# A change to a kernel

A Trainium2 kernel in Tile. Each change is traced through the code before it is run; then its result is given, and at the end why.

## The inputs

From the reference program:

~~~python
D_MODEL = 1024
BATCH = 1
SEQ = 256
DEPTH = 2
HEAD_DIM = 64
N_HEADS_MOBA = 6
N_HEADS_MLA = 4
N_HEADS_FOX = 6
MOBA_BLOCK = 256
MOBA_TOPK = 3
MOBA_Q_BLOCK = 32
Q_BLOCK = 128
MLA_Q_RANK = 256
MLA_KV_RANK = 128
MLA_NOPE_DIM = 64
MLA_ROPE_DIM = 32
MLA_V_DIM = 64
MLA_QK_DIM = MLA_NOPE_DIM + MLA_ROPE_DIM
ROPE_THETA = 10000.0
T5_BUCKETS = 32
T5_MAX_DIST = 1024
D_FF = 2816
CONV_WIDTH = 3
NORM_EPS = 1e-6
NEG_INF = -1e30
W_MOBA = N_HEADS_MOBA * HEAD_DIM
W_MLA = N_HEADS_MLA * MLA_V_DIM
W_FOX = N_HEADS_FOX * HEAD_DIM
MIX_WIDTH = W_MOBA + W_MLA + W_FOX
PROJ_SIZES = (W_MOBA, W_MOBA, W_MOBA, MLA_Q_RANK, MLA_KV_RANK, MLA_ROPE_DIM, W_FOX, W_FOX, W_FOX, N_HEADS_FOX)
PROJ_COLS = sum(PROJ_SIZES)
kernel_name = "hymba_moba_mla_fox_convffn"
_drawn_inputs = setup_inputs
def setup_inputs(seed: int = 0) -> dict:
    key = jax.random.key(seed)
    ks = jax.random.split(key, 20)
    f32 = jnp.float32
    def nrm(k, shape, fan_in):
        return jax.random.normal(k, shape, f32) * (fan_in ** -0.5)
    def gain(k, shape):
        return 1.0 + 0.1 * jax.random.normal(k, shape, f32)
    L = DEPTH
    return {
        "x": jax.random.normal(ks[0], (BATCH, SEQ, D_MODEL), f32),
        "rel_bias": 0.5 * jax.random.normal(ks[1], (T5_BUCKETS, N_HEADS_MOBA), f32),
        "ln_mix_pre": gain(ks[2], (L, D_MODEL)),
        "ln_mix_post": gain(ks[3], (L, D_MODEL)),
        "ln_ffn_pre": gain(ks[4], (L, D_MODEL)),
        "ln_ffn_post": gain(ks[5], (L, D_MODEL)),
        "w_in": nrm(ks[6], (L, D_MODEL, PROJ_COLS), D_MODEL),
        "b_f": 2.0 + 0.5 * jax.random.normal(ks[7], (L, N_HEADS_FOX), f32),
        "q_norm": gain(ks[8], (L, MLA_Q_RANK)),
        "kv_norm": gain(ks[9], (L, MLA_KV_RANK)),
        "w_uq": nrm(ks[10], (L, MLA_Q_RANK, N_HEADS_MLA * MLA_QK_DIM), MLA_Q_RANK),
        "w_ukv": nrm(ks[11], (L, MLA_KV_RANK, N_HEADS_MLA * (MLA_NOPE_DIM + MLA_V_DIM)), MLA_KV_RANK),
        "w_o": nrm(ks[12], (L, MIX_WIDTH, D_MODEL), MIX_WIDTH),
        "w_up": nrm(ks[13], (L, D_MODEL, 2 * D_FF), D_MODEL),
        "conv_w": nrm(ks[14], (L, CONV_WIDTH, 2 * D_FF), CONV_WIDTH),
        "conv_b": 0.01 * jax.random.normal(ks[15], (L, 2 * D_FF), f32),
        "w_down": nrm(ks[16], (L, D_FF, D_MODEL), D_FF),
    }
def setup_inputs(seed=0):
    import zlib
    import numpy as np
    out = dict(_drawn_inputs(seed))
    spreads = {}
    factors = {'conv_b': 4.448}
    for name, (base, spread) in spreads.items():
        noise = np.random.default_rng([zlib.crc32(name.encode()), seed]).standard_normal(out[name].shape)
        drawn = base * np.exp(spread * noise) if base else spread * noise
        out[name] = __import__('jax').numpy.asarray(drawn.astype(out[name].dtype))
    for name, factor in factors.items():
        out[name] = (out[name] * factor).astype(out[name].dtype)
    return out
~~~

## The kernel

This version passes the check below. Lines that stand in the diff are not repeated here, as marked.

~~~python
import math
from contextlib import ExitStack
import numpy as np
import concourse.bass as bass
import concourse.tile as tile
from concourse import mybir
from concourse._compat import with_exitstack
F32 = mybir.dt.float32
F32R = mybir.dt.float32r
AF = mybir.ActivationFunctionType
ALU = mybir.AluOpType
AX = mybir.AxisListType
D = 1024
S = 256
L = 2
HA, HB, HC = 6, 4, 6
# ... lines 17 to 22 stand in the diff
C_ID, C_U, C_J, C_M, C_R = 0, 128, 384, 512, 768
C_W = C_R + 2 * 96
def _consts():
    c = np.zeros((128, C_W), np.float32)
    p = np.arange(128)
    c[p, C_ID + p] = 1.0
    c[:, C_U:C_U + 128] = (p[:, None] <= p[None, :])
    c[:, C_U + 128:C_U + 256] = 1.0
    c[p, C_J + 127 - p] = 1.0
    j = np.arange(256)
    c[:, C_M:C_M + 256] = np.where(j[None, :] <= p[:, None] + 128, 0.0, NEG)
    inv = (np.float32(10000.0) ** (-np.arange(16, dtype=np.float32) / np.float32(16))).astype(np.float32)
    ang = np.arange(S, dtype=np.float32)[:, None] * inv[None, :]
    cos, sin = np.cos(ang).astype(np.float32), np.sin(ang).astype(np.float32)
    s = np.float32(QK ** -0.5)
    for t in range(2):
        r = slice(t * 128, (t + 1) * 128)
        tab = np.concatenate([cos[r], cos[r], sin[r], cos[r] * s, cos[r] * s, sin[r] * s], axis=1)
        c[:, C_R + t * 96:C_R + (t + 1) * 96] = tab
    n = np.arange(S)
    large = 16 + (np.log(np.maximum(n, 1).astype(np.float32) / np.float32(16))
                  / np.float32(math.log(64)) * np.float32(16)).astype(np.int32)
    bucket = np.where(n < 16, n, np.minimum(large, 31))
    oh = np.zeros((32, 256), np.float32)
    oh[bucket[255 - n], n] = 1.0
    return c, oh
@with_exitstack
def kernel_body(ctx: ExitStack, tc: tile.TileContext, x, rel_bias, ln_mix_pre, ln_mix_post,
                             ln_ffn_pre, ln_ffn_post, w_in, b_f, q_norm, kv_norm, w_uq, w_ukv, w_o,
                             w_up, conv_w, conv_b, w_down, cst_d, oh_d, out):
    nc = tc.nc
    pool = lambda n, b, **k: ctx.enter_context(tc.tile_pool(name=n, bufs=b, **k))
    const = pool("const", 1)
# ... lines 56 to 63 stand in the diff
    wk_p = pool("wkp", 4, space=bass.MemoryType.PSUM)
    drm = pool("drm", 1, space=bass.MemoryType.DRAM)
    def wk():
# ... lines 67 to 85 stand in the diff
    mask = cst[:, C_M:C_M + 256]
    mhalf = const.tile([128, 1], F32, name="mhalf")
    nc.vector.memset(mhalf, -0.5)
    epsb = const.tile([128, 1], F32, name="epsb")
    nc.vector.memset(epsb, EPS)
# ... lines 91 to 117 stand in the diff
    nxt = [0]
    def load_next():
        key, (src, shp) = slabs[nxt[0]]
        nxt[0] += 1
        n = int(np.prod(shp))
        st = stage.tile([128, 1024], F32, name="st")
        h = wpool.tile([128, 1024], F32R, name="wh")
        lo = wpool.tile([128, 1024], F32R, name="wl")
        def view(t):
            v = t[:, :n]
            return v if len(shp) == 1 else v.rearrange("p (a b) -> p a b", b=shp[-1])
        nc.sync.dma_start(view(st), src)
# ... lines 130 to 136 stand in the diff
        return loaded[key]
    def mm3(o, stat, mov, start, stop):
        nc.tensor.matmul(o, stat[0], mov[0], start=start, stop=False)
        nc.tensor.matmul(o, stat[0], mov[1], start=False, stop=False)
        nc.tensor.matmul(o, stat[1], mov[0], start=False, stop=stop)
    def split(src, dh, dl):
        nc.scalar.activation(dh, src, AF.Copy)
        nc.vector.tensor_tensor(dl, src, dh.bitcast(F32), op=ALU.subtract)
    def rstd(ms):
        r = small.tile([128, 1], F32, name="r")
# ... lines 147 to 164 stand in the diff
        ms = small.tile([128, 1], F32, name="ms")
# ... lines 166 to 252 stand in the diff
                r = rstd(ms)
# ... lines 254 to 268 stand in the diff
            nc.scalar.activation(e, az, AF.Exp, scale=-1.0)
            u = small.tile([128, 6], F32, name="u")
            nc.vector.tensor_scalar(u, e, 1.0, None, op0=ALU.add)
            lg = small.tile([128, 6], F32, name="lg")
            nc.scalar.activation(lg, u, AF.Ln)
            nc.vector.scalar_tensor_tensor(e, u, -1.0, e, op0=ALU.add, op1=ALU.subtract)
# ... lines 275 to 439 stand in the diff
                                         bias=cv[:, 132 + cj:133 + cj])
                for g in range(2):
                    cj = 22 * g + j
                    nc.vector.scalar_tensor_tensor(y[:, g, 1:], u[:, g, :S - 1], cv[:, 44 + cj:45 + cj],
                                                   y[:, g, 1:], op0=ALU.mult, op1=ALU.add)
                    nc.vector.scalar_tensor_tensor(y[:, g, 2:], u[:, g, :S - 2], cv[:, cj:cj + 1],
                                                   y[:, g, 2:], op0=ALU.mult, op1=ALU.add)
                ge = work.tile([128, S], F32, name="ge", tag="ns", bufs=3)
                nc.scalar.activation(ge, y[:, 0, :], AF.Gelu_apprx_tanh)
                hv = work.tile([128, S], F32, name="hv", tag="pr", bufs=3)
                nc.vector.tensor_tensor(hv, ge, y[:, 1, :], op=ALU.mult)
# ... lines 451 to 479 stand in the diff
def kernel(**inputs):
    import concourse.bacc as _bacc
    import concourse.tile as _tile
    from concourse.bass_utils import run_bass_kernel_spmd as _run
    nc = _bacc.Bacc("TRN2", target_bir_lowering=False, num_devices=1)
    arrays, args = {}, []
    cst, oh = _consts()
    data = {n: inputs[n] for n in _INS}
    data["cst"], data["oh"] = cst, oh
    for name, a in data.items():
        a = np.ascontiguousarray(np.asarray(a))
        arrays[f"in_{name}_dram"] = a
        args.append(nc.dram_tensor(f"in_{name}_dram", a.shape, mybir.dt.from_np(a.dtype), kind="ExternalInput").ap())
    for i, (shape, dtype) in enumerate(_OUTS):
        args.append(nc.dram_tensor(f"out_{i}_dram", shape, mybir.dt.from_np(np.dtype(dtype)),
                                   kind="ExternalOutput").ap())
    with _tile.TileContext(nc) as tc:
        kernel_body(tc, *args)
    r = _run(nc, [arrays], core_ids=[0])
    return r.results[0]["out_0_dram"]
~~~

## The check

Each version is built for the chip and then run in the instruction-level simulator with its race detector on. The run must end, and the outputs must be finite and agree with the reference within bounds. A version can fail by a data race, a semaphore race, a deadlock, NaN or inf, wrong values, a read of memory that it has not written, or a refusal by the build. The simulator fills memory that was never written with NaN and refuses most reads of bytes that still belong to an earlier tile. Tile gives a tile its slot at its first write; tiles of one tag take their slots in the order in which the code first writes them, while other ready work may be reordered; a deadlock over slots is found when the kernel is built.

## Change 1, to the kernel above

~~~diff
--- before.py
+++ after.py
@@ -17,6 +17,10 @@
 PCOLS = 2726
 FF = 2816
 NJ = FF // 128
+NI = NJ // 2
+AHEAD = 4
+LAG = 1
+SKEW = 4
 EPS = 1e-6
 NEG = -1e30
 QK = 96
@@ -56,8 +60,8 @@
     stage = pool("stage", 3)
     wpool = pool("wpool", 8)
     xtp = pool("xtp", 2)
+    q4 = pool("q4", 7)
     lay = pool("lay", 1)
-    big = pool("big", 1)
     work = pool("work", 2)
     small = pool("small", 4)
     acc_p = pool("accp", 2, space=bass.MemoryType.PSUM)
@@ -67,19 +71,22 @@
         return wk_p.tile([128, 512], F32, name="wk")
     def acc():
         return acc_p.tile([128, 2, 512], F32, name="acc")
+    def t2(shape, dt=F32):
+        return work.tile(shape, dt, name="t2", bufs=4)
     def bcast(ap, n):
         return bass.AP(tensor=ap.tensor, offset=ap.offset, ap=[[0, 128], [1, n]])
+    def tok(t):
+        return slice(t * 128, t * 128 + 128)
     xt = [const.tile([128, D], F32, name=f"x{t}") for t in range(2)]
     x_v = x.rearrange("b (t p) d -> (b t) p d", p=128)
-    nc.sync.dma_start(xt[0], x_v[0])
     cst = const.tile([128, C_W], F32, name="cst")
     def gain(ap):
         g = lay.tile([128, D], F32, name="gain", bufs=2)
         nc.sync.dma_start(g, bcast(ap, D))
         return g
+    nc.sync.dma_start(xt[0], x_v[0])
     g_pre = gain(ln_mix_pre[0])
     nc.sync.dma_start(cst, cst_d)
-    nc.sync.dma_start(xt[1], x_v[1])
     ident = cst[:, C_ID:C_ID + 128]
     umat = cst[:, C_U:C_U + 256]
     jmat = cst[:, C_J:C_J + 128]
@@ -91,27 +98,36 @@
     def plan():
         for l in range(L):
             wi = w_in[l].rearrange("(k p) c -> p k c", p=128)
-            for nm, c0, n in (("c", 1152, 416), ("f", 2336, 390), ("v", 768, 384)):
+            def nat_slabs(nm, c0, n):
                 for h in range(4):
                     yield (l, nm, h), (wi[:, 2 * h:2 * h + 2, c0:c0 + n], (2, n))
-            for nm, c0 in (("qa", 0), ("qc", 1568)):
+            def qk_slabs(nm, c0):
                 for i in range(6):
                     k = 4 * (i % 2)
                     yield (l, nm, i), (wi[:, k:k + 4, c0 + 256 * (i // 2):c0 + 256 * (i // 2) + 256], (4, 256))
-                if nm == "qa":
-                    yield (l, "uq", 0), (w_uq[l].rearrange("(k p) c -> p k c", p=128), (2, 384))
-                    yield (l, "uk", 0), (w_ukv[l], (512,))
+            yield from nat_slabs("c", 1152, 416)
+            yield from nat_slabs("v", 768, 384)
+            qa_ = list(qk_slabs("qa", 0))
+            yield from qa_[:2]
+            yield (l, "uq", 0), (w_uq[l].rearrange("(k p) c -> p k c", p=128), (2, 384))
+            yield (l, "uk", 0), (w_ukv[l], (512,))
+            yield from qa_[2:]
+            yield from nat_slabs("f", 2336, 390)
+            yield from qk_slabs("qc", 1568)
             wo = w_o[l].rearrange("(k p) c -> k p c", p=128)
             for i in range(8):
                 yield (l, "o", i), (wo[i], (1024,))
             wu = w_up[l].rearrange("(k p) c -> p k c", p=128)
             wd = w_down[l].rearrange("(k p) c -> k p c", p=128)
-            for i in range(NJ // 2):
-                for nm, c0 in (("g", 0), ("u", FF)):
-                    for h in range(2):
-                        yield (l, nm, 2 * i + h), (wu[:, 4 * h:4 * h + 4, c0 + 256 * i:c0 + 256 * i + 256], (4, 256))
-                for a in range(2):
-                    yield (l, "d", 2 * i + a), (wd[2 * i + a], (1024,))
+            for i in range(NI + 1):
+                if i < NI:
+                    for nm, c0 in (("g", 0), ("u", FF)):
+                        for h in range(2):
+                            yield (l, nm, 2 * i + h), (wu[:, 4 * h:4 * h + 4, c0 + 256 * i:c0 + 256 * i + 256],
+                                                       (4, 256))
+                if i:
+                    for a in range(2):
+                        yield (l, "d", 2 * i - 2 + a), (wd[2 * i - 2 + a], (1024,))
     slabs = list(plan())
     index = {k: i for i, (k, _) in enumerate(slabs)}
     loaded = {}
@@ -130,7 +146,6 @@
         nc.scalar.activation(h[:, :n], st[:, :n], AF.Copy)
         nc.vector.tensor_tensor(lo[:, :n], st[:, :n], h[:, :n].bitcast(F32), op=ALU.subtract)
         loaded[key] = (view(h), view(lo))
-    AHEAD = 4
     def slab(key):
         while nxt[0] <= min(index[key] + AHEAD, len(slabs) - 1):
             load_next()
@@ -147,18 +162,19 @@
         nc.gpsimd.tensor_tensor(r, ms, epsb, op=ALU.add)
         nc.gpsimd.tensor_tensor(r, r, mhalf, op=ALU.pow)
         return r
-    def prenorm(t, g, xh, xl):
+    def prenorm(t, g):
         sq = work.tile([128, D], F32, name="scr")
         ms = small.tile([128, 1], F32, name="ms")
         nc.scalar.activation(sq, xt[t], AF.Square, scale=1.0 / 32, accum_out=ms)
         r = rstd(ms)
-        hn = sq
-        nc.vector.scalar_tensor_tensor(hn, xt[t], r, g, op0=ALU.mult, op1=ALU.mult)
+        nc.vector.scalar_tensor_tensor(sq, xt[t], r, g, op0=ALU.mult, op1=ALU.mult)
+        return sq
+    def to_feat(t, hn, xh, xl):
         for q in range(2):
             ps = wk().rearrange("p (c f) -> p c f", c=4)
             for c in range(4):
                 nc.tensor.transpose(ps[:, c, :], hn[:, (4 * q + c) * 128:(4 * q + c + 1) * 128], ident)
-            s = (slice(None), slice(4 * q, 4 * q + 4), slice(t * 128, t * 128 + 128))
+            s = (slice(None), slice(4 * q, 4 * q + 4), tok(t))
             split(ps, xh[s], xl[s])
     def postnorm(t, a, g):
         sq = work.tile([128, D], F32, name="scr")
@@ -166,87 +182,75 @@
         av = a.rearrange("p a b -> p (a b)")
         nc.scalar.activation(sq, av, AF.Square, scale=1.0 / 32, accum_out=ms)
         r = rstd(ms)
-        y = sq
-        nc.vector.scalar_tensor_tensor(y, av, r, g, op0=ALU.mult, op1=ALU.mult)
-        nc.vector.tensor_tensor(xt[t], xt[t], y, op=ALU.add)
-    def tok(t):
-        return slice(t * 128, t * 128 + 128)
+        nc.vector.scalar_tensor_tensor(sq, av, r, g, op0=ALU.mult, op1=ALU.mult)
+        nc.vector.tensor_tensor(xt[t], xt[t], sq, op=ALU.add)
     wbias = const.tile([128, HA, S], F32, name="wbias")
-    def make_bias():
-        oh = work.tile([32, 256 + HA], F32, name="oh", tag="t2", bufs=4)
+    hk = []
+    def bias_start():
+        oh = t2([32, 256 + HA])
         nc.sync.dma_start(oh[:, :256], oh_d)
         nc.sync.dma_start(oh[:, 256:], rel_bias)
         ps = wk()
         nc.tensor.matmul(ps[:HA, :256], oh[:, 256:], oh[:, :256], start=True, stop=True)
-        rr = work.tile([HA, 384], F32, name="rr", tag="t2", bufs=4)
+        rr = t2([HA, 384])
         nc.vector.memset(rr[:, 256:], NEG)
         nc.vector.tensor_copy(rr[:, :256], ps[:HA, :256])
         sd = drm.tile([HA, 384], F32, name="sd")
         nc.sync.dma_start(sd, rr)
-        hk = xtp.tile([128, HA, S], F32, name="hk", tag="xh")
-        nc.sync.dma_start(hk, bass.AP(tensor=sd.tensor, offset=sd.offset, ap=[[1, 128], [384, HA], [1, S]]))
+        hk.append(xtp.tile([128, HA, S], F32, name="hk", tag="xh"))
+        nc.sync.dma_start(hk[0], bass.AP(tensor=sd.tensor, offset=sd.offset, ap=[[1, 128], [384, HA], [1, S]]))
+    def bias_end():
         for i in range(3):
             ps = wk()
-            nc.tensor.matmul(ps, jmat, hk[:, 2 * i:2 * i + 2, :].rearrange("p a b -> p (a b)"),
+            nc.tensor.matmul(ps, jmat, hk[0][:, 2 * i:2 * i + 2, :].rearrange("p a b -> p (a b)"),
                              start=True, stop=True)
             nc.scalar.activation(wbias[:, 2 * i:2 * i + 2, :].rearrange("p a b -> p (a b)"), ps, AF.Copy)
-    def attend(t, qT, kT, bias, vs, o):
-        n = 128 * (t + 1)
-        sc = wk()
-        nc.tensor.matmul(sc[:, :n], qT[:, tok(t)], kT[:, :n], start=True, stop=True)
-        ns = work.tile([128, S], F32, name="ns", bufs=3)
-        nm = small.tile([128, 1], F32, name="nm")
-        nc.vector.tensor_tensor_reduce(out=ns[:, :n], in0=sc[:, :n], in1=bias, scale=-1.0, scalar=3.0e38,
-                                       op0=ALU.add, op1=ALU.min, accum_out=nm)
-        pr = work.tile([128, S], F32, name="pr", bufs=3)
-        sm = small.tile([128, 1], F32, name="sm")
-        nc.scalar.activation(pr[:, :n], ns[:, :n], AF.Exp, scale=-1.0, bias=nm, accum_out=sm)
-        ri = small.tile([128, 1], F32, name="ri")
-        nc.vector.reciprocal(ri, sm)
-        nc.vector.tensor_scalar(pr[:, :n], pr[:, :n], ri, None, op0=ALU.mult)
-        pT = wk()
-        for kb in range(t + 1):
-            nc.tensor.transpose(pT[:, kb * 128:kb * 128 + 128], pr[:, kb * 128:kb * 128 + 128], ident)
-        pS = work.tile([128, S], F32, name="pS", bufs=3)
-        nc.scalar.activation(pS[:, :n], pT[:, :n], AF.Copy)
-        for kb in range(t + 1):
-            nc.tensor.matmul(o, vs[kb], pS[:, kb * 128:kb * 128 + 128], start=kb == 0, stop=kb == t)
+    out_v = out.rearrange("b (t p) d -> (b t) p d", p=128)
+    identr = const.tile([6, 6], F32R, name="identr")
+    nc.vector.tensor_copy(identr, ident[:6, :6])
+    pend = []
+    hn_next = [None, None]
     for l in range(L):
-        g_post = gain(ln_mix_post[l])
-        lc = lay.tile([128, 390], F32, name="lc", bufs=1)
-        nc.sync.dma_start(lc[:, :256], bcast(q_norm[l], 256))
-        nc.sync.dma_start(lc[:, 256:384], bcast(kv_norm[l], 128))
-        nc.sync.dma_start(lc[:, 384:390], bcast(b_f[l], 6))
+        lc = lay.tile([128, 390], F32, name="lc")
         xh = xtp.tile([128, 8, S], F32R, name="xh")
         xl = xtp.tile([128, 8, S], F32R, name="xl")
+        vs = [q4.tile([128, 1024], F32, name="q4") for _ in range(2)]
+        qs = [q4.tile([128, 4, S], F32, name="q4") for _ in range(2)]
+        def vtile(kind, t, h):
+            if kind == "a":
+                return vs[0][:, t * 384 + h * 64:t * 384 + h * 64 + 64]
+            if kind == "c":
+                return vs[1][:, t * 384 + h * 64:t * 384 + h * 64 + 64]
+            return vs[t][:, 768 + h * 64:768 + h * 64 + 64]
+        def feat(i):
+            return qs[i // 4][:, i % 4, :]
+        def nat_piece(ps, nm, t, n, h):
+            wh, wl = slab((l, nm, h))
+            for k in range(2):
+                kk = 2 * h + k
+                mm3(ps[:, :n], (xh[:, kk, tok(t)], xl[:, kk, tok(t)]), (wh[:, k, :], wl[:, k, :]),
+                    kk == 0, kk == 7)
         def nat(nm, t, n):
             ps = wk()
             for h in range(4):
-                wh, wl = slab((l, nm, h))
-                for k in range(2):
-                    kk = 2 * h + k
-                    mm3(ps[:, :n], (xh[:, kk, tok(t)], xl[:, kk, tok(t)]), (wh[:, k, :], wl[:, k, :]),
-                        kk == 0, kk == 7)
+                nat_piece(ps, nm, t, n, h)
             return ps
-        va = lay.tile([128, 2, 384], F32, name="va")
-        vc = lay.tile([128, 2, 384], F32, name="vc")
-        cT_ = big.tile([128, 2, 3, S], F32R, name="cT", tag="b6")
+        cT_ = lay.tile([128, 2, 3, S], F32R, name="cT", tag="b6")
         cT = [cT_[:, 0], cT_[:, 1]]
         kr = lay.tile([128, 2, 32], F32, name="kr")
         sp = lay.tile([128, 2, 6], F32, name="sp")
         def rope(dst, src, tab, nh):
             cs = tab[:, None, 0:32].to_broadcast([128, nh, 32])
             sn = tab[:, None, 32:48].to_broadcast([128, nh, 16])
-            a = work.tile([128, 2, nh, 32], F32, name=f"rp{nh}")
+            a = work.tile([128, 2, HB, 32], F32, name="rp", bufs=1)[:, :, :nh, :]
             nc.vector.tensor_tensor(a[:, 1, :, 0:16], src[:, :, 16:32], sn, op=ALU.mult)
             nc.vector.tensor_tensor(a[:, 1, :, 16:32], src[:, :, 0:16], sn, op=ALU.mult)
             nc.vector.tensor_tensor(a[:, 0], src, cs, op=ALU.mult)
             nc.vector.tensor_tensor(dst[:, :, 0:16], a[:, 0, :, 0:16], a[:, 1, :, 0:16], op=ALU.subtract)
             nc.vector.tensor_tensor(dst[:, :, 16:32], a[:, 0, :, 16:32], a[:, 1, :, 16:32], op=ALU.add)
-        def c_group(t):
-            ps = nat("c", t, 416)
-            sq = work.tile([128, D], F32, name="scr")
-            cn = work.tile([128, 384], F32, name="cn", tag="t2", bufs=4)
+        def c_norm(t, ps):
+            sq = t2([128, 384])
+            cn = t2([128, 384])
             for o, n in ((0, 256), (256, 128)):
                 ms = small.tile([128, 1], F32, name="ms")
                 nc.scalar.activation(sq[:, o:o + n], ps[:, o:o + n], AF.Square, scale=n ** -0.5, accum_out=ms)
@@ -254,15 +258,16 @@
                 nc.vector.scalar_tensor_tensor(cn[:, o:o + n], ps[:, o:o + n], r, lc[:, o:o + n],
                                                op0=ALU.mult, op1=ALU.mult)
             rope(kr[:, t:t + 1, :], ps[:, None, 384:416], cst[:, C_R + 96 * t:C_R + 96 * t + 48], 1)
+            return cn
+        def c_feat(t, cn):
             pt = wk()
             for c in range(3):
                 nc.tensor.transpose(pt[:, c * 128:c * 128 + 128], cn[:, c * 128:c * 128 + 128], ident)
             split(pt[:, :384].rearrange("p (c f) -> p c f", c=3), cT[0][:, :, tok(t)], cT[1][:, :, tok(t)])
-        def f_group(t):
-            ps = nat("f", t, 390)
+        def f_end(t, ps):
             z = small.tile([128, 6], F32, name="z")
             nc.vector.tensor_tensor(z, ps[:, 384:390], lc[:, 384:390], op=ALU.add)
-            nc.scalar.activation(vc[:, t, :], ps[:, :384], AF.Copy)
+            nc.scalar.activation(vs[1][:, t * 384:t * 384 + 384], ps[:, :384], AF.Copy)
             az = small.tile([128, 6], F32, name="az")
             nc.vector.scalar_tensor_tensor(az, z, -1.0, z, op0=ALU.mult, op1=ALU.max)
             e = small.tile([128, 6], F32, name="e")
@@ -275,165 +280,278 @@
             nc.vector.tensor_tensor(lg, lg, e, op=ALU.subtract)
             nc.vector.tensor_scalar(z, z, -1.0, 0.0, op0=ALU.mult, op1=ALU.max)
             nc.vector.tensor_tensor(sp[:, t, :], z, lg, op=ALU.add)
-        def v_group(t):
-            ps = nat("v", t, 384)
-            nc.scalar.activation(va[:, t, :], ps[:, :384], AF.Copy)
-        prenorm(0, g_pre, xh, xl)
-        c_group(0)
-        f_group(0)
-        prenorm(1, g_pre, xh, xl)
-        c_group(1)
-        f_group(1)
-        v_group(0)
-        v_group(1)
-        if l == 0:
-            make_bias()
-        def qk_group(nm, dst):
-            for i in range(3):
-                ps = wk().rearrange("p (a b) -> p a b", a=2)
-                proj(ps[:, 0, :], ps[:, 1, :], nm, i, xh, xl)
-                for a in range(2):
-                    f = 2 * i + a
-                    nc.scalar.activation(dst[:, f, :], ps[:, a, :], AF.Copy, scale=0.125 if f < 3 else 1.0)
-        def proj(o0_, o1_, nm, i, ah, al):
-            w = [slab((l, nm, 2 * i + h)) for h in range(2)]
-            for a, o in ((0, o0_), (1, o1_)):
-                c = slice(a * 128, a * 128 + 128)
-                for k in range(8):
-                    wh, wl = w[k // 4]
-                    mm3(o, (wh[:, k % 4, c], wl[:, k % 4, c]), (ah[:, k, :], al[:, k, :]), k == 0, k == 7)
-        qa = lay.tile([128, 6, S], F32, name="qa", tag="q6")
-        qk_group("qa", qa)
-        uqh, uql = slab((l, "uq", 0))
-        ukh, ukl = slab((l, "uk", 0))
-        qb = lay.tile([QK, HB, S], F32, name="qb", tag="q4", bufs=2)
-        kb_ = lay.tile([QK, HB, S], F32, name="kb", tag="q4", bufs=2)
-        vb = lay.tile([128, 2, HB, 64], F32, name="vb")
-        def mla(t):
+        def proj(o, nm, i, a, k0, ah, al):
+            wh, wl = slab((l, nm, 2 * i + k0 // 4))
+            c = slice(a * 128, a * 128 + 128)
+            for k in range(k0, k0 + 4):
+                mm3(o, (wh[:, k % 4, c], wl[:, k % 4, c]), (ah[:, k, :], al[:, k, :]), k == 0, k == 7)
+        def qk_end(i, ps, base):
+            for a in range(2):
+                f = 2 * i + a
+                nc.scalar.activation(feat(base + f), ps[:, a, :], AF.Copy, scale=0.125 if f < 3 else 1.0)
+        def qk_group(nm, i, base):
+            ps = wk().rearrange("p (a b) -> p a b", a=2)
+            for a in range(2):
+                for k0 in (0, 4):
+                    proj(ps[:, a, :], nm, i, a, k0, xh, xl)
+            qk_end(i, ps, base)
+        qbk = []
+        qk_nat = {}
+        def mla_up(t):
+            uqh, uql = slab((l, "uq", 0))
+            ukh, ukl = slab((l, "uk", 0))
             s_ = float(np.float32(QK ** -0.5))
             ps = wk()
             for k in range(2):
                 mm3(ps[:, :384], (cT[0][:, k, tok(t)], cT[1][:, k, tok(t)]), (uqh[:, k, :], uql[:, k, :]),
                     k == 0, k == 1)
             pq = ps[:, :384].rearrange("p (h e) -> p h e", e=QK)
-            qn = work.tile([128, HB, QK], F32, name="qn", tag="t2", bufs=4)
+            qn = t2([128, HB, QK])
             nc.scalar.activation(qn[:, :, :64], pq[:, :, :64], AF.Copy, scale=s_)
             rope(qn[:, :, 64:], pq[:, :, 64:], cst[:, C_R + 96 * t + 48:C_R + 96 * t + 96], HB)
             pk_ = wk()
             mm3(pk_, (cT[0][:, 2, tok(t)], cT[1][:, 2, tok(t)]), (ukh, ukl), True, True)
             pk = pk_.rearrange("p (h e) -> p h e", e=128)
-            kn = work.tile([128, HB, QK], F32, name="kn", tag="t2", bufs=4)
+            kn = t2([128, HB, QK])
             nc.scalar.activation(kn[:, :, :64], pk[:, :, :64], AF.Copy)
             nc.vector.tensor_copy(kn[:, :, 64:], kr[:, t:t + 1, :].to_broadcast([128, HB, 32]))
-            nc.scalar.activation(vb[:, t], pk[:, :, 64:], AF.Copy)
-            for src, dst in ((qn, qb), (kn, kb_)):
+            nc.scalar.activation(vs[t][:, 768:].rearrange("p (h e) -> p h e", e=64), pk[:, :, 64:], AF.Copy)
+            qk_nat[t] = (qn, kn)
+        def mla_feat(t):
+            for src, dst in zip(qk_nat[t], qbk):
                 pt = wk()
                 for h in range(HB):
                     nc.tensor.transpose(pt[:QK, h * 128:h * 128 + 128], src[:, h, :], ident)
-                nc.vector.tensor_copy(dst[:, :, tok(t)], pt[:QK].rearrange("p (h q) -> p h q", h=HB))
-        mla(0)
-        mla(1)
-        nb = [big.tile([128, HC, 128 * (t + 1)], F32, name=f"nb{t}", tag=("b3", "b6")[t]) for t in range(2)]
-        def fox():
-            gps = wk()
+                nc.vector.tensor_copy(dst[:QK, :, tok(t)], pt[:QK].rearrange("p (h q) -> p h q", h=HB))
+        nb = []
+        fx = {}
+        def fox_sum():
+            gps = acc()[:, 0, :]
+            nc.tensor.matmul(gps[:6, 16:272], sp[:, 0, :], umat, start=True, stop=False)
+            nc.tensor.matmul(gps[:6, 144:272], sp[:, 1, :], umat[:, :128], start=False, stop=True)
             nc.tensor.matmul(gps[:, 0:6], umat[:, :128], sp[:, 0, :], start=True, stop=True)
             nc.tensor.matmul(gps[:, 6:12], umat[:, 128:], sp[:, 0, :], start=True, stop=False)
             nc.tensor.matmul(gps[:, 6:12], umat[:, :128], sp[:, 1, :], start=False, stop=True)
+            gr = lay.tile([6, 2, S], F32R, name="gr")
+            split(gps[:6, 16:272], gr[:, 0, :], gr[:, 1, :])
             g = lay.tile([128, 12], F32, name="g")
             nc.vector.tensor_copy(g, gps[:, :12])
-            for i in range(3):
-                ps = wk().rearrange("p (a b) -> p a b", a=2)
-                for a in range(2):
-                    h = 2 * i + a
-                    nc.tensor.matmul(ps[:, a, :], sp[:, 0, h:h + 1].to_broadcast([128, 128]), umat,
-                                     start=True, stop=False)
-                    nc.tensor.matmul(ps[:, a, 128:], sp[:, 1, h:h + 1].to_broadcast([128, 128]), umat[:, :128],
-                                     start=False, stop=True)
-                for a in range(2):
-                    h = 2 * i + a
-                    for t in range(2):
-                        n = 128 * (t + 1)
-                        nc.vector.scalar_tensor_tensor(nb[t][:, h, :], ps[:, a, :n], g[:, 6 * t + h:6 * t + h + 1],
-                                                       mask[:, 256 - n:], op0=ALU.subtract, op1=ALU.add)
-        fox()
+            fx["g"], fx["gr"] = g, gr
+            nb.extend(lay.tile([128, HC, 128 * (t + 1)], F32, name=f"nb{t}", tag=("b3", "b6")[t]) for t in range(2))
+        def fox_bias(i):
+            g, gr = fx["g"], fx["gr"]
+            ps = acc()[:, 0, :].rearrange("p (a b) -> p a b", a=2)
+            for a in range(2):
+                sel = identr[:, 2 * i + a:2 * i + a + 1].to_broadcast([6, 128])
+                nc.tensor.matmul(ps[:, a, :], sel, gr[:, 0, :], start=True, stop=False)
+                nc.tensor.matmul(ps[:, a, :], sel, gr[:, 1, :], start=False, stop=True)
+            for a in range(2):
+                h = 2 * i + a
+                for t in range(2):
+                    n = 128 * (t + 1)
+                    nc.vector.scalar_tensor_tensor(nb[t][:, h, :], ps[:, a, :n], g[:, 6 * t + h:6 * t + h + 1],
+                                                   mask[:, 256 - n:], op0=ALU.subtract, op1=ALU.add)
+        def head_qk(hd):
+            q, k, bias, _, _ = hd
+            sc = wk()
+            nc.tensor.matmul(sc[:, :128], q[:, :128], k[:, :128], start=True, stop=True)
+            nc.tensor.matmul(sc[:, 128:384], q[:, 128:], k, start=True, stop=True)
+            ns = work.tile([128, 384], F32, name="ns", bufs=3)
+            nm = small.tile([128, 2], F32, name="nm")
+            pr = work.tile([128, 384], F32, name="pr", bufs=3)
+            sm = small.tile([128, 2], F32, name="sm")
+            ri = small.tile([128, 2], F32, name="ri")
+            rg = (slice(0, 128), slice(128, 384))
+            for t in range(2):
+                nc.vector.tensor_tensor_reduce(out=ns[:, rg[t]], in0=sc[:, rg[t]], in1=bias[t], scale=-1.0,
+                                               scalar=3.0e38, op0=ALU.add, op1=ALU.min,
+                                               accum_out=nm[:, t:t + 1])
+                nc.scalar.activation(pr[:, rg[t]], ns[:, rg[t]], AF.Exp, scale=-1.0, bias=nm[:, t:t + 1],
+                                     accum_out=sm[:, t:t + 1])
+            nc.vector.reciprocal(ri, sm)
+            for t in range(2):
+                nc.vector.tensor_scalar(pr[:, rg[t]], pr[:, rg[t]], ri[:, t:t + 1], None, op0=ALU.mult)
+            return pr
+        def head_t(pr):
+            pT = wk()
+            for kb in range(3):
+                nc.tensor.transpose(pT[:, kb * 128:kb * 128 + 128], pr[:, kb * 128:kb * 128 + 128], ident)
+            pS = work.tile([128, 384], F32, name="pS", bufs=3)
+            nc.scalar.activation(pS, pT[:, :384], AF.Copy)
+            return pS
+        def head_pv(hd, pS, o):
+            v, r = hd[3], hd[4]
+            nc.tensor.matmul(o[r, :], v[0], pS[:, :256], start=True, stop=False)
+            nc.tensor.matmul(o[r, 128:], v[1], pS[:, 256:], start=False, stop=True)
+        def heads():
+            for h in range(HA):
+                r = slice(64 * (h % 2), 64 * (h % 2) + 64)
+                yield (lambda h=h, r=r: (feat(h // 2)[r], feat(3 + h // 2)[r], [wbias[:, h, 128:], wbias[:, h, :]],
+                                         [vtile("a", t, h) for t in range(2)], r))
+            for h in range(HB):
+                r = slice(64 * (h % 2), 64 * (h % 2) + 64)
+                yield (lambda h=h, r=r: (qbk[0][:QK, h, :], qbk[1][:QK, h, :], [mask[:, 128:], mask],
+                                         [vtile("b", t, h) for t in range(2)], r))
+            for h in range(HC):
+                r = slice(64 * (h % 2), 64 * (h % 2) + 64)
+                yield (lambda h=h, r=r: (feat(6 + h // 2)[r], feat(9 + h // 2)[r], [nb[0][:, h, :], nb[1][:, h, :]],
+                                         [vtile("c", t, h) for t in range(2)], r))
+        if l == 0:
+            hn = [prenorm(0, g_pre), None]
+            slab((l, "c", 0))
+            nc.sync.dma_start(xt[1], x_v[1])
+            hn[1] = prenorm(1, g_pre)
+            bias_start()
+        else:
+            hn = hn_next
+        nc.sync.dma_start(lc[:, :256], bcast(q_norm[l], 256))
+        nc.sync.dma_start(lc[:, 256:384], bcast(kv_norm[l], 128))
+        nc.sync.dma_start(lc[:, 384:390], bcast(b_f[l], 6))
+        g_post = gain(ln_mix_post[l])
+        to_feat(0, hn[0], xh, xl)
+        cps = nat("c", 0, 416)
+        cn0 = c_norm(0, cps)
+        vps = nat("v", 0, 384)
+        nc.scalar.activation(vs[0][:, :384], vps[:, :384], AF.Copy)
+        to_feat(1, hn[1], xh, xl)
+        cps = nat("c", 1, 416)
+        cn1 = c_norm(1, cps)
+        c_feat(0, cn0)
+        vps = nat("v", 1, 384)
+        nc.scalar.activation(vs[0][:, 384:768], vps[:, :384], AF.Copy)
+        c_feat(1, cn1)
+        qk_group("qa", 0, 0)
+        mla_up(0)
+        mla_up(1)
+        qk_group("qa", 1, 0)
+        qbk.extend(q4.tile([128, 4, S], F32, name="q4") for _ in range(2))
+        mla_feat(0)
+        mla_feat(1)
+        if l == 0:
+            bias_end()
+        qk_group("qa", 2, 0)
+        qs.append(q4.tile([128, 4, S], F32, name="q4"))
         mh = xtp.tile([128, 8, S], F32R, name="xh")
         ml = xtp.tile([128, 8, S], F32R, name="xl")
-        def evict_o(t, o, c0, c1):
-            s = (slice(None), slice(c0, c1), tok(t))
-            split(o[:, c0:c1, :], mh[s], ml[s])
-        def attn_a(t, o):
-            n = 128 * (t + 1)
-            for h in range(HA):
-                c, r = h // 2, slice(64 * (h % 2), 64 * (h % 2) + 64)
-                attend(t, qa[r, c, :], qa[r, 3 + c, :], wbias[:, h, 256 - n:],
-                       [va[:, kb, h * 64:h * 64 + 64] for kb in range(t + 1)], o[r, c, :])
-        def attn_b(t, o):
-            n = 128 * (t + 1)
-            for h in range(HB):
-                c, r = 3 + h // 2, slice(64 * (h % 2), 64 * (h % 2) + 64)
-                attend(t, qb[:, h, :], kb_[:, h, :], mask[:, 256 - n:],
-                       [vb[:, kb, h, :] for kb in range(t + 1)], o[r, c, :])
-                if h == 1:
-                    evict_o(t, o, 0, 4)
-        def attn_c(t, o, qc):
-            for h in range(HC):
-                c, r = 5 + h // 2, slice(64 * (h % 2), 64 * (h % 2) + 64)
-                attend(t, qc[r, h // 2, :], qc[r, 3 + h // 2, :], nb[t][:, h, :],
-                       [vc[:, kb, h * 64:h * 64 + 64] for kb in range(t + 1)], o[r, c, :])
-            evict_o(t, o, 4, 8)
-        def out_tile():
-            return acc().rearrange("p a (c q) -> p (a c) q", c=4)
-        def w_out(t):
-            a = acc()
-            for k in range(8):
-                wh, wl = slab((l, "o", k))
-                for n in range(2):
-                    c = slice(n * 512, n * 512 + 512)
-                    mm3(a[:, n, :], (mh[:, k, tok(t)], ml[:, k, tok(t)]), (wh[:, c], wl[:, c]), k == 0, k == 7)
-            return a
-        o0 = out_tile()
-        attn_a(0, o0)
-        o1 = out_tile()
-        attn_a(1, o1)
-        qc = lay.tile([128, 6, S], F32, name="qc", tag="q6")
-        qk_group("qc", qc)
-        attn_b(0, o0)
-        attn_b(1, o1)
-        attn_c(0, o0, qc)
-        attn_c(1, o1, qc)
+        fill = []
+        def f_fill(t):
+            st = {}
+            def piece(h):
+                if h == 0:
+                    st["ps"] = acc()[:, 0, :]
+                nat_piece(st["ps"], "f", t, 390, h)
+                if h == 3:
+                    f_end(t, st["ps"])
+            return [(1.0, lambda h=h: piece(h)) for h in range(4)]
+        def qc_fill(i):
+            st = {}
+            def piece(a, k0):
+                if a == 0 and k0 == 0:
+                    st["ps"] = acc()[:, 0, :].rearrange("p (a b) -> p a b", a=2)
+                proj(st["ps"][:, a, :], "qc", i, a, k0, xh, xl)
+                if a == 1 and k0 == 4:
+                    qk_end(i, st["ps"], 6)
+            return [(1.3, lambda a=a, k0=k0: piece(a, k0)) for a in range(2) for k0 in (0, 4)]
+        fill += f_fill(0) + f_fill(1) + qc_fill(0) + [(1.2, fox_sum)] + qc_fill(1)
+        fill += [(0.4, lambda i=i: fox_bias(i)) for i in range(3)] + qc_fill(2)
+        wacc = {}
+        def wo_piece(t, k):
+            if t not in wacc:
+                wacc[t] = acc()
+            a = wacc[t]
+            wh, wl = slab((l, "o", k))
+            for n in range(2):
+                c = slice(n * 512, n * 512 + 512)
+                mm3(a[:, n, :], (mh[:, k, tok(t)], ml[:, k, tok(t)]), (wh[:, c], wl[:, c]), k == 0, k == 7)
+        def pump(us):
+            while fill and us > 0:
+                c, f = fill.pop(0)
+                f()
+                us -= c
+        hl = list(heads())
+        hd, pr, pS, ot = {}, {}, {}, {}
+        def step(n, per):
+            if n < 16:
+                hd[n] = hl[n]()
+                pr[n] = head_qk(hd[n])
+            pump(per / 2)
+            m = n - LAG
+            if 0 <= m < 16:
+                pS[m] = head_t(pr[m])
+            pump(per / 2)
+            if 0 <= m < 16:
+                c = m // 2
+                if m % 2 == 0:
+                    ot[c] = wk()[:, :256]
+                head_pv(hd[m], pS[m], ot[c])
+                if m % 2 == 1:
+                    split(ot[c], mh[:, c, :], ml[:, c, :])
+        total = sum(c for c, _ in fill)
+        for n in range(10):
+            step(n, total / 10)
+        pump(1e9)
+        wo = [(0, k) for k in range(4)] + [(1, k) for k in range(4)] + [(0, 4), (0, 5), (0, 6), (1, 4), (0, 7)]
+        wo += [(1, 5), (1, 6), (1, 7)]
+        fill += [(1.3, lambda t=t, k=k: wo_piece(t, k)) for t, k in wo]
+        for n in range(10, 16 + LAG):
+            step(n, 1.3)
         g_fpre = gain(ln_ffn_pre[l])
-        a0 = w_out(0)
-        postnorm(0, a0, g_post)
+        while len(fill) > 3:
+            pump(0.1)
+        postnorm(0, wacc[0], g_post)
+        hn0 = prenorm(0, g_fpre)
+        pump(1e9)
+        postnorm(1, wacc[1], g_post)
+        hn1 = prenorm(1, g_fpre)
         fh = xtp.tile([128, 8, S], F32R, name="xh")
         fl = xtp.tile([128, 8, S], F32R, name="xl")
-        prenorm(0, g_fpre, fh, fl)
-        a1 = w_out(1)
-        postnorm(1, a1, g_post)
-        prenorm(1, g_fpre, fh, fl)
+        to_feat(0, hn0, fh, fl)
         g_fpost = gain(ln_ffn_post[l])
         if l + 1 < L:
             g_pre = gain(ln_mix_pre[l + 1])
-        ct = lay.tile([88, 2, 128], F32, name="ct")
+        ct = t2([88, 2, 128])
         cw = conv_w[l].rearrange("k (j p) -> (k j) p", p=128)
         nc.sync.dma_start(ct[:, 0, :], cw[0:88])
         nc.sync.dma_start(ct[:44, 1, :], cw[88:132])
         nc.sync.dma_start(ct[44:88, 1, :], conv_b[l].rearrange("(j p) -> j p", p=128))
-        ps = wk()
-        nc.tensor.transpose(ps[:, 0:88], ct[:, 0, :], ident[:88, :88])
-        nc.tensor.transpose(ps[:, 88:176], ct[:, 1, :], ident[:88, :88])
-        cv = lay.tile([128, 176], F32, name="cv", bufs=2)
-        nc.vector.tensor_copy(cv, ps[:, :176])
-        ac = [None, None]
+        cv = lay.tile([128, 176], F32, name="cv")
+        def conv_prep():
+            ps = wk()
+            nc.tensor.transpose(ps[:, 0:88], ct[:, 0, :], ident[:88, :88])
+            nc.tensor.transpose(ps[:, 88:176], ct[:, 1, :], ident[:88, :88])
+            nc.vector.tensor_copy(cv, ps[:, :176])
+        def up_nat(i, t):
+            ps = wk()
+            for g, nm in ((0, "g"), (1, "u")):
+                for k in range(8):
+                    wh, wl = slab((l, nm, 2 * i + k // 4))
+                    mm3(ps[:, 256 * g:256 * g + 256], (fh[:, k, tok(t)], fl[:, k, tok(t)]),
+                        (wh[:, k % 4, :], wl[:, k % 4, :]), k == 0, k == 7)
+            un = t2([128, 512])
+            nc.scalar.activation(un, ps, AF.Copy)
+            return un
+        def up_feat(un):
+            us = [wk().rearrange("p (a b) -> p a b", a=2) for _ in range(2)]
+            for a in range(2):
+                for t in range(2):
+                    for g in range(2):
+                        nc.tensor.transpose(us[a][:, g, tok(t)], un[t][:, 256 * g + 128 * a:256 * g + 128 * a + 128],
+                                            ident)
+            return us
         def up(i):
             us = [wk().rearrange("p (a b) -> p a b", a=2) for _ in range(2)]
-            proj(us[0][:, 0, :], us[1][:, 0, :], "g", i, fh, fl)
-            proj(us[0][:, 1, :], us[1][:, 1, :], "u", i, fh, fl)
+            for g, nm in ((0, "g"), (1, "u")):
+                for a in range(2):
+                    for k0 in (0, 4):
+                        proj(us[a][:, g, :], nm, i, a, k0, fh, fl)
+            return us
+        def conv_glu(i, us):
             res = []
-            hp = lay.tile([128, 2, 2, S], F32R, name="hp", tag="q4", bufs=2)
+            hp = q4.tile([128, 2, 2, S], F32R, name="hp", tag="q4")
             for a in range(2):
                 j = 2 * i + a
                 u = us[a]
-                y = work.tile([128, 2, S], F32, name="y", tag="t2", bufs=4)
+                y = t2([128, 2, S])
                 for g in range(2):
                     cj = 22 * g + j
                     nc.scalar.activation(y[:, g, :], u[:, g, :], AF.Identity, scale=cv[:, 88 + cj:89 + cj],
@@ -451,29 +569,51 @@
                 split(hv, hp[:, a, 0, :], hp[:, a, 1, :])
                 res.append((hp[:, a, 0, :], hp[:, a, 1, :]))
             return res
-        def down(i, hs, t):
+        ac = []
+        hs = {}
+        def down(i, t):
             for a in range(2):
                 j = 2 * i + a
                 wh, wl = slab((l, "d", j))
                 for n in range(2):
                     c = slice(n * 512, n * 512 + 512)
-                    mm3(ac[t][:, n, :], (hs[a][0][:, tok(t)], hs[a][1][:, tok(t)]), (wh[:, c], wl[:, c]),
+                    mm3(ac[t][:, n, :], (hs[i][a][0][:, tok(t)], hs[i][a][1][:, tok(t)]), (wh[:, c], wl[:, c]),
                         j == 0, j == NJ - 1)
-        prev = None
-        for i in range(NJ // 2):
-            cur = up(i)
-            if prev is not None:
-                if i == 1:
-                    ac = [acc(), acc()]
-                for t in range(2):
-                    down(i - 1, prev, t)
-            prev = cur
-        out_v = out.rearrange("b (t p) d -> (b t) p d", p=128)
-        for t in range(2):
-            down(NJ // 2 - 1, prev, t)
-            postnorm(t, ac[t], g_fpost)
-            if l == L - 1:
-                nc.sync.dma_start(out_v[t], xt[t])
+        un = {}
+        un[0, 0] = up_nat(0, 0)
+        un[1, 0] = up_nat(1, 0)
+        to_feat(1, hn1, fh, fl)
+        conv_prep()
+        un[0, 1] = up_nat(0, 1)
+        un[1, 1] = up_nat(1, 1)
+        for i in range(2):
+            hs[i] = conv_glu(i, up_feat([un[i, 0], un[i, 1]]))
+        ac.extend(acc() for _ in range(2))
+        late = []
+        for i in range(2, NI):
+            us = up(i)
+            hs[i] = conv_glu(i, us)
+            for j in ((0, 1) if i == 2 else (i - 1,)):
+                down(j, 0)
+                if j >= NI - SKEW:
+                    late.append(j)
+                else:
+                    down(j, 1)
+        down(late.pop(0), 1)
+        down(NI - 1, 0)
+        late.append(NI - 1)
+        postnorm(0, ac[0], g_fpost)
+        if l + 1 < L:
+            hn_next[0] = prenorm(0, g_pre)
+        else:
+            nc.sync.dma_start(out_v[0], xt[0])
+        for j in late:
+            down(j, 1)
+        postnorm(1, ac[1], g_fpost)
+        if l + 1 < L:
+            hn_next[1] = prenorm(1, g_pre)
+        else:
+            nc.sync.dma_start(out_v[1], xt[1])
 _INS = ['x', 'rel_bias', 'ln_mix_pre', 'ln_mix_post', 'ln_ffn_pre', 'ln_ffn_post', 'w_in', 'b_f', 'q_norm',
         'kv_norm', 'w_uq', 'w_ukv', 'w_o', 'w_up', 'conv_w', 'conv_b', 'w_down']
 _OUTS = [((1, 256, 1024), 'float32')]
~~~

### Trace

1. The hunks in order.
 - Constants: `NI = 11`, `AHEAD = 4`, `LAG = 1`, `SKEW = 4`.
 - Pools: `big` goes and `q4` (7 buffers) comes; helpers `t2` (4 buffers) and `tok` are added.
 - The loads of `xt[0]` and `xt[1]` move.
 - `plan()`: new slab order c, v, part of qa, uq, uk, rest of qa, f, qc, o, then g/u with d one group later.
 - `prenorm` is split into `prenorm` and `to_feat`; the bias is split into `bias_start` and `bias_end`; `identr` is added.
 - Layer body: V tiles in `vs`, q/k tiles in `qs` and `qbk`, all of tag `q4`; cT and nb move to `lay`.
 - Fox: row sums `gr`, broadcast through `identr`.
 - Attention: one call serves both token tiles, `sc` [128, 384], a `wk` tile per head pair, and a `fill` list pumped between heads.
 - `w_out` becomes `wo_piece` entries of that list.
 - FFN: `up_nat`, `up_feat`, `conv_glu`, and late `down` for token tile 1.

2. Space. In bytes per partition: const 8192+3840+6144+3·32 = 18272; stage 12288; wpool 16·4096 = 65536; xtp 4·8192 = 32768; q4 7·4096 = 28672. lay: gain 8192, lc 1568, b6 6144, b3 3072, gr 2048, cv 704, kr 256, sp and g 128, in all 22112. work: scr 8192, t2 8192, rp 1024, ns, pr and pS 3·4608, in all 31232. small: ten tags of four 32-byte slots, 1280. The total is 212160. The Trainium skill's SBUF page leaves about 208 KiB after the descriptor scratch, so several hundred bytes remain. PSUM: two acc tiles of two banks and four wk banks make 8.

3. Slabs. Can loading run out of slots? `c` and `v` take 8 slabs, and `nat("v", 0)` at h=3 asks for index 11, needing c0's slot. That slot is freed by `nat("c", 1)`, later in the code but independent of the blocked load, so ready work may pass it. In the FFN, d14 is read by `down(7, 1)` after the loop while g20, eight loads later, needs a slot, which `up(9)` can free. `down(7, 1)` needs only hs[7], d14, d15 and ac[1], none of them downstream of g20. d20 can likewise take a slot that `up(10)` frees. No cycle.

4. q4. First writers: vs, qs and qbk make 7 tiles in 7 slots. `vs[0][:, :768]` comes from v, `vs[1][:, :768]` from `f_end`, and `vs[t][:, 768:]` from `mla_up`. `feat(0..11)` covers three tiles. Each range is written before its head in code order: the first ten steps use kinds a and b, and `pump(1e9)` finishes f, qc and fox before head 10. hp tiles 7 to 10 are held at the end, 4 of 7 slots. Closed.

5. Fox. `gps[:6, 16:272]` is the cumulative sum of sp tile 0, with the second matmul adding tile 1 into 144:272. Its group is complete before `gps[:, 0:6]` starts and clears the bank's bits, which leaves data alone (PSUM page). `sel` picks row h of `gr`, hi plus lo, and nb gets ps − g + mask as before. nb1 takes cT's slot after `mla_up` has read it.

6. Head arithmetic. `pr` holds t0 in columns 0:128 and t1 in columns 128:384. `pS[:, :256]` is key block 0 for all queries and `pS[:, 256:]` is key block 1 for tile 1; `head_pv` adds the latter into `o[r, 128:]`. Even heads write partitions 0-63 and odd heads 64-127, in different quadrants, so their starts do not clear each other. The values agree.

7. The wo order against the writes of mh. Does every piece follow the `split` of its chunk? The code is `fill += [(1.3, ...wo_piece...) for t, k in wo]`, then `for n in range(10, 16 + LAG): step(n, 1.3)`. Each step calls `pump(per / 2)` twice with 0.65. In `pump`, 0.65 > 0 pops one entry, us becomes −0.65, and it stops: two pieces per step over seven steps.
 - Chunk writes: `split(ot[c], mh[:, c, :], ml[:, c, :])` runs at the end of step n for odd m = n − 1. Chunk 3 is written at n=8, chunk 4 at n=10, 5 at 12, 6 at 14, 7 at 16.
 - n=10: (0,0), (0,1). n=11: (0,2), (0,3). n=12: (1,0), (1,1). n=13: (1,2), (1,3).
 - n=14: (0,4), (0,5), with chunks 4 and 5 written. n=15: (0,6), (1,4), with chunk 6 written at n=14.
 - n=16: the first pump pops entry 12, (0,7); the second pops (1,5).
 In step 16, both pumps come before `head_pv(hd[15], ...)` and the split of chunk 7. So `mm3(a[:, n, :], (mh[:, k, tok(t)], ml[:, k, tok(t)]), ...)` with k=7 is emitted before any line writes mh[:, 7, :] or ml[:, 7, :].

8. Could a dependency put that read later? Tile orders accesses in the order they are traced; the later split is only a write after this read. There is no earlier writer to wait on.
 - In layer 0, the tag-xh slots go to `hk` (6144 bytes) and `xh`; mh follows into hk's slot once `bias_end` has read it. Chunk 7 sits at bytes 7168 to 8191, beyond hk.
 - ml takes the second xl slot, not used before. Both ranges were never written.
 - `while len(fill) > 3` finds two entries left and does nothing, so nothing repeats the piece.

9. Remaining FFN places. `up_feat`, `conv_prep` before `conv_glu`, and `down` order j = 0 first and 10 last for each tile all agree; for tile 1 the late list is 7, then 8, 9, 10.

10. Forecast. Space, slots and arithmetic are expected to hold. Piece (0,7) reads chunk 7 of mh and ml ahead of its only writer on every schedule, in layer 0 already. The read of unwritten bytes should be met first; the NaN it would carry into wacc[0] is its consequence.

Verdict before the run: it reads memory that it has not written, or goes out of bounds (chance of passing: 4 in 100).

### Result

The version read memory that it had not written, or went out of bounds.

~~~text
RuntimeError: Attempt to read data for sbuf tensor xh_680 (id: 117) accessed memory that's uninitialized
~~~

## Trying a fix

Step 7 found this: `xh_680` is likely layer 0's `mh`, allocated as `xh`, and piece (0,7) reads chunk 7 before head 15's `split`. A repair must stop both pumps of step 16; the `while len(fill) > 3` loop then issues (0,7) after it.

~~~diff
--- before.py
+++ after.py
@@ -495,5 +495,5 @@
         fill += [(1.3, lambda t=t, k=k: wo_piece(t, k)) for t, k in wo]
         for n in range(10, 16 + LAG):
-            step(n, 1.3)
+            step(n, 1.3 if n < 16 else 0)
         g_fpre = gain(ln_ffn_pre[l])
         while len(fill) > 3:
~~~

Steps 10 to 15 pop twelve entries, the last being (0,6) and (1,4), so every chunk read there is already written. Step 16 pops none and writes chunk 7. Four entries remain; the loop pops (0,7), which completes `wacc[0]`, and leaves (1,5), (1,6), (1,7) for the last pump. No tile or byte is added, and the slab order is unchanged. A fault further on, in the FFN slots or the fox sums, could have been hidden. Chance of passing: 88 in 100.

The patched version passed the check.

The pass confirms the patched order: `(0, 7)` leaves in the `while len(fill) > 3` loop, past step 16. The patched version was not run on a chip. The try's sentence that a repair must stop both pumps of step 16 is too strong: with `(1, 5)` and `(1, 6)` ahead of `(0, 7)` in `wo` and the loop's bound lowered to `> 1`, both pumps could stay, since chunks 5 and 6 are already written. The patch cures the fault and gives up the two `wo_piece` entries interleaved with head 15's last work. The order still rests on `LAG = 1`: with 2, `(0, 6)` would leave in step 15 ahead of the `split` of chunk 6.

## Why change 1 failed

The rule is from the code: an access traced before its writer has no writer to wait for. A piece of work queued by cost must therefore leave the queue after the line that writes what it reads. The starting kernel kept that order by calling `w_out` after all `evict_o` calls.

A chip would be harmed: by the code, output tile 0 would sum stale bytes in place of heads 14 and 15.

The trace in hindsight. Steps 7 and 8 decided it.

Step 3 is false in "at h=3 asks for index 11, needing c0's slot". With eight slots, index 11 needs the slot of index 3, which is c3. The slot of c0 is needed by index 8, already asked for at h=0, since 4 + 4 = 8. `nat("c", 1)` frees both, so its conclusion holds. Step 1 is loose in listing `tok` as added: the diff only moves it up from below `postnorm`, which changes nothing.

The simulator pass of the patched version settles the open doubts on slots, the several hundred spare bytes and the attention values for the build and simulator only.

To carry over. When work pieces are interleaved by a cost budget, count the pops per call from the loop's stop test, overdraft included, and check for every chunk that each piece reading it is emitted after the line that writes it.
